# A change to a kernel

A Trainium2 kernel in Tile for eight cores. Each change is traced through the code before it is run; then its result is given, and at the end why.

## The inputs

From the reference program:

~~~python
D_MODEL = 1024
BATCH = 1
SEQ = 256
DEPTH = 1
N_HEADS = 8
HEAD_DIM = 64
ATTN_WIDTH = N_HEADS * HEAD_DIM
CONV_WIDTH = D_MODEL // 2
CONV_KERNEL = 31
MOBA_BLOCK = 256
MOBA_TOPK = 3
Q_CHUNK = 64
D_FF = 4 * D_MODEL
EPS = 1e-6
IN_COLS = 3 * ATTN_WIDTH + 2 * CONV_WIDTH + 2 * D_MODEL
kernel_name = "hybrid_moba_conformer_conv_block"
_drawn_inputs = setup_float32
def setup_float32(seed: int = 0) -> dict:
    key = jax.random.key(0)
    ks = jax.random.split(key, 20)
    n = jax.random.normal
    f = jnp.float32
    return {
        "x": n(ks[0], (BATCH, SEQ, D_MODEL), f),
        "g_mix": 1.0 + 0.02 * n(ks[1], (DEPTH, D_MODEL), f),
        "w_in": n(ks[2], (DEPTH, D_MODEL, IN_COLS), f) * D_MODEL ** -0.5,
        "b_glu": 0.02 * n(ks[3], (DEPTH, 2 * CONV_WIDTH), f),
        "w_dw": n(ks[4], (DEPTH, CONV_KERNEL, CONV_WIDTH), f) * CONV_KERNEL ** -0.5,
        "b_dw": 0.02 * n(ks[5], (DEPTH, CONV_WIDTH), f),
        "ln_g": 1.0 + 0.02 * n(ks[6], (DEPTH, CONV_WIDTH), f),
        "ln_b": 0.02 * n(ks[7], (DEPTH, CONV_WIDTH), f),
        "w_conv_pw": n(ks[8], (DEPTH, CONV_WIDTH, D_MODEL), f) * CONV_WIDTH ** -0.5,
        "b_conv_pw": 0.02 * n(ks[9], (DEPTH, D_MODEL), f),
        "w_attn_up": n(ks[10], (DEPTH, ATTN_WIDTH, D_MODEL), f) * ATTN_WIDTH ** -0.5,
        "w_out": n(ks[11], (DEPTH, D_MODEL, D_MODEL), f) * D_MODEL ** -0.5,
        "g_ffn": 1.0 + 0.02 * n(ks[12], (DEPTH, D_MODEL), f),
        "w_ff1": n(ks[13], (DEPTH, D_MODEL, D_FF), f) * D_MODEL ** -0.5,
        "w_ff2": n(ks[14], (DEPTH, D_FF, D_MODEL), f) * D_FF ** -0.5,
        "g_final": 1.0 + 0.02 * n(ks[15], (D_MODEL,), f),
    }
def setup_float32(seed=0):
    import zlib
    import numpy as np
    out = dict(_drawn_inputs(seed))
    spreads = {}
    factors = {'g_mix': 6.01,
     'b_glu': 8.0,
     'b_dw': 12.966,
     'ln_g': 26.14,
     'ln_b': 26.5,
     'b_conv_pw': 18.977,
     'g_ffn': 8.832,
     'g_final': 8.102}
    for name, (base, spread) in spreads.items():
        noise = np.random.default_rng([zlib.crc32(name.encode()), seed]).standard_normal(out[name].shape)
        drawn = base * np.exp(spread * noise) if base else spread * noise
        out[name] = __import__('jax').numpy.asarray(drawn.astype(out[name].dtype))
    for name, factor in factors.items():
        out[name] = (out[name] * factor).astype(out[name].dtype)
    return out
def setup_inputs():
    return {k: jnp.asarray(v).astype(jnp.bfloat16) for k, v in setup_float32(0).items()}
~~~

## The kernel

This version passes the check below.

~~~python
import concourse.bass as bass
from concourse import mybir
ALL = ("core_a", "core_b", "hbm")
A = mybir.AluOpType
F = mybir.ActivationFunctionType
E = mybir.EngineType
BF = mybir.dt.bfloat16
F32 = mybir.dt.float32
I32 = mybir.dt.int32
X = mybir.AxisListType.X
EPS = 1e-6
def input_shard_spec():
    return {
        "w_dw": (None, None, ALL),
        "b_dw": (None, ALL),
        "w_conv_pw": (None, None, ALL),
        "b_conv_pw": (None, ALL),
        "w_attn_up": (None, None, ALL),
        "w_out": (None, None, ALL),
        "g_ffn": (None, ALL),
        "w_ff1": (None, None, ALL),
        "w_ff2": (None, ALL, None),
    }
def kernel(tc, ins, outs):
    nc = tc.nc
    out = outs[0]
    v, s, g, pe, sp = nc.vector, nc.scalar, nc.gpsimd, nc.tensor, nc.sync
    G = [list(range(8))]
    with tc.sbuf_pool(name="sb", bufs=1) as P, tc.psum_pool(name="ps", bufs=7) as PP, tc.psum_pool(name="pw", bufs=1) as PW:
        def T(shape, dt=BF, name=None):
            return P.tile(shape, dt, name=name)
        def ps(shape, dt=F32):
            return PP.tile(shape, dt, name="bank", tag="bank")
        H = range(2)
        zmsg = [T([128, 38], I32, name=f"zmsg{t}") for t in H]
        zall = [T([128, 8, 38], I32, name=f"zall{t}") for t in H]
        omsg = [T([64, 128], name=f"omsg{t}") for t in H]
        oall = [T([128, 4, 128], name=f"oall{t}") for t in H]
        mmsg = [T([128, 128], name=f"mmsg{t}") for t in H]
        mall = [T([128, 8, 128], name=f"mall{t}") for t in H]
        xmsg = [T([128, 128], name=f"xmsg{t}") for t in H]
        xall = [T([128, 8, 128], name=f"xall{t}") for t in H]
        rmsg = T([128, 2, 128], name="rmsg")
        rall = T([128, 2, 128], name="rall")
        smsg = T([128, 2], I32, name="smsg")
        sall = T([128, 8, 2], I32, name="sall")
        part = [[T([128, 512], name=f"part{t}{n}") for n in H] for t in H]
        yall = [[T([128, 512], name=f"yall{t}{n}") for n in H] for t in H]
        fmsg = [T([64, 256], name=f"fmsg{t}") for t in H]
        fall = [T([64, 8, 256], name=f"fall{t}") for t in H]
        shared = zall + oall + mall + xall + [rall, sall] + yall[0] + yall[1] + fall
        x_sb = T([128, 2, 1024], name="x_sb")
        xin = ins["x"][0].rearrange("(t p) f -> p t f", p=128)
        w_in = ins["w_in"][0]
        wag = T([128, 8, 2, 64], name="wag")
        wqk = T([128, 8, 2, 64], name="wqk")
        wv = T([128, 8, 64], name="wv")
        wga = T([128, 8, 128], name="wga")
        wgc = T([128, 8, 128], name="wgc")
        prow = T([32, 128], name="prow")
        gmix = T([128, 8], name="gmix")
        gB = T([128, 512], name="gB")
        brow = T([128, 832], name="brow")
        wup = T([128, 4, 128], name="wup")
        wcv = T([128, 4, 128], name="wcv")
        wo = T([128, 8, 128], name="wo")
        xmy = T([128, 2, 128], name="xmy")
        w1 = T([128, 8, 512], name="w1")
        w2 = T([128, 4, 1024], name="w2")
        gfin = T([64, 256], name="gfin")
        warm_ps = PW.tile([128, 128], F32, name="warm")
        ones = T([128, 128], name="ones")
        ident = T([128, 128], name="ident")
        mask = T([128, 128], name="mask")
        def warm(n):
            for _ in range(n):
                pe.matmul(warm_ps[:], lhsT=ones[:], rhs=ones[:], start=True, stop=True)
        with tc.manual_schedule(engines={E.PE, E.Activation, E.DVE, E.Pool, E.SP}), \
                tc.collective(replica_groups=G, shared_outs=[a[:] for a in shared], sems=16) as cc:
            sm = list(cc.sems)
            s.dma_start(out=x_sb[:, 0], in_=xin[:, 0])
            s.dma_start(out=x_sb[:, 1], in_=xin[:, 1])
            pid = sp.partition_id()
            def cols(dst, c0, n):
                return sp.dma_start(out=dst, in_=w_in[:, bass.ds(pid * n + c0, n)].rearrange("(p j) d -> p j d", j=8))
            v.memset(ones[:], 1.0)
            v.memset(brow[:], 0.0)
            v.memset(ident[:], 0.0)
            v.memset(prow[:], 0.0)
            g.affine_select(out=ident[:], in_=ident[:], compare_op=A.not_equal, fill=1.0, base=0, pattern=[[-1, 128]], channel_multiplier=1)
            sp.dma_start(out=gmix[:], in_=ins["g_mix"][0].rearrange("(p j) -> p j", j=8))
            cols(wag[:, :, 0], 1536, 64)
            cols(wag[:, :, 1], 2048, 64)
            wdw = ins["w_dw"][0]
            g.dma_start(out=prow[0:15, :], in_=wdw[0:30, :].rearrange("(j two) c -> j (two c)", two=2))
            g.dma_start(out=prow[15:16, 0:64], in_=wdw[30:31, :])
            g.dma_start(out=prow[17:18, :], in_=ins["g_ffn"][0:1, :])
            bgl = ins["b_glu"].rearrange("o (s n) -> o s n", s=2)
            sp.dma_start(out=brow[0:1, 704:832].rearrange("o (s d) -> o s d", s=2), in_=bgl[:, :, bass.ds(pid * 64, 64)])
            sp.dma_start(out=prow[16:17, :].rearrange("o (s d) -> o s d", s=2), in_=bgl[:, :, bass.ds(pid * 64, 64)])
            cols(wqk[:, :, 0], 0, 64)
            cols(wqk[:, :, 1], 512, 64)
            cols(wv[:], 1024, 64)
            cols(wga[:], 2560, 128)
            sp.dma_start(out=brow[0:1, 0:64], in_=ins["b_dw"][0:1, :])
            sp.dma_start(out=brow[0:1, 64:192], in_=ins["b_conv_pw"][0:1, :])
            sp.dma_start(out=brow[0:1, 192:704], in_=ins["ln_b"][0:1, :])
            sp.dma_start(out=gB[:], in_=ins["ln_g"][0].unsqueeze(0).to_broadcast([128, 512]))
            cols(wgc[:], 3584, 128)
            sp.dma_start(out=wup[:], in_=ins["w_attn_up"][0].rearrange("(p c) n -> p c n", c=4))
            sp.dma_start(out=wcv[:], in_=ins["w_conv_pw"][0].rearrange("(p c) n -> p c n", c=4))
            sp.dma_start(out=wo[:], in_=ins["w_out"][0].rearrange("(p j) n -> p j n", j=8))
            sp.dma_start(out=xmy[:], in_=ins["x"][0].rearrange("(t p) f -> p t f", p=128)[:, :, bass.ds(pid * 128, 128)])
            w1v = ins["w_ff1"][0].rearrange("(p j) n -> p j n", j=8)
            w2v = ins["w_ff2"][0].rearrange("(m p) n -> p m n", p=128)
            def after(load, ins):
                tc.add_manual_dep(load.ins, ins.ins.name, mybir.DependencyInfo(mybir.DependencyClass.Sync, mybir.DependencyReason.DATA))
            def ld_w1(ins, *ii):
                for i in ii:
                    after(sp.dma_start(out=w1[:, 2 * i:2 * i + 2], in_=w1v[:, 2 * i:2 * i + 2]), ins)
            def ld_w2(ins, *ii):
                for i in ii:
                    after(sp.dma_start(out=w2[:, i], in_=w2v[:, i]), ins)
            def ld_gfin(ins):
                after(sp.dma_start(out=gfin[:], in_=ins_gf), ins)
            ins_gf = ins["g_final"].rearrange("(q f) -> q f", q=4).unsqueeze(0).to_broadcast([16, 4, 256])
            warm(42)
            zz = T([128, 288], name="zz")
            nhalf = T([128, 1], F32, name="nhalf")
            tiny = T([1, 1], F32, name="tiny")
            v.memset(nhalf[:], -0.5)
            v.memset(mask[:], 0.0)
            g.affine_select(out=mask[:], in_=mask[:], compare_op=A.is_ge, fill=-1e30, base=0, pattern=[[-1, 128]], channel_multiplier=1)
            s.activation(tiny[:], nhalf[0:1, :], F.Tanh)
            v.memset(zz[:], 0.0)
            ident2 = T([128, 128], name="ident2")
            i2 = T([128, 64], name="i2")
            half = T([128, 128], name="half")
            v.memset(half[:], 0.5)
            v.tensor_scalar(ident2[:], ident[:], 2.0, None, op0=A.mult)
            v.tensor_copy(i2[0:64], ident[0:64, 0:64])
            v.tensor_copy(i2[64:128], ident[64:128, 64:128])
            B = T([128, 16], F32, name="B")
            b4 = T([64, 16], F32, name="b4")
            selq = T([128, 4, 64], name="selq")
            rsel = T([128, 2, 64], name="rsel")
            bsum = T([64, 64], F32, name="bsum")
            rpad = T([128, 2, 384], name="rpad")
            def sel_consts():
                v.memset(selq[:], 0.0)
                v.tensor_reduce(B[:], ident[:].rearrange("k (r p) -> k p r", r=8), axis=X, op=A.add)
                for q in range(4):
                    v.tensor_copy(selq[:, q].rearrange("k (p q) -> k q p", q=4)[:, q], B[:])
                for h in H:
                    v.tensor_copy(rsel[:, h].rearrange("k (p q) -> k q p", q=4), ident[:].rearrange("k (q h p) -> k h q p", q=4, h=2)[:, h])
                v.tensor_reduce(b4[:], ident[0:64, 0:64].rearrange("k (p q) -> k p q", q=4), axis=X, op=A.add)
                v.tensor_copy(bsum[:].rearrange("k (p q) -> k p q", q=4), b4[:].unsqueeze(2).to_broadcast([64, 16, 4]))
            xT = T([128, 8, 256], name="xT")
            junk = T([128, 512], name="junk")
            junk2 = T([128, 512], F32, name="junk2")
            ms = T([128, 2, 2], F32, name="ms")
            mse = T([128, 2], F32, name="mse")
            r = T([128, 2], F32, name="r")
            dr = T([128, 2, 128], name="dr")
            gmixf = T([128, 8], F32, name="gmixf")
            hcol = T([128, 32], F32, name="hcol")
            wd = T([128, 16, 64], name="wd")
            def sq(t):
                s.activation(junk[:], x_sb[:, t, 0:512], F.Square, scale=1.0 / 32, accum_out=ms[:, t, 0:1])
                v.tensor_tensor_reduce(out=junk2[:], in0=x_sb[:, t, 512:1024], in1=x_sb[:, t, 512:1024], scale=1.0 / 1024, scalar=0.0, op0=A.mult, op1=A.add, accum_out=ms[:, t, 1:2])
            def rstd(t):
                v.tensor_scalar(mse[:, t:t + 1], ms[:, t, 0:1], ms[:, t, 1:2], EPS, op0=A.add, op1=A.add)
                g.tensor_tensor(r[:, t:t + 1], mse[:, t:t + 1], nhalf[:, 0:1], op=A.pow)
            pb, pa, pc = [None, None], [None, None], [None, None]
            def xt_mm(t):
                pc[t], pb[t], pa[t] = ps([128, 128]), ps([128, 3, 128]), ps([128, 4, 128])
                xv = x_sb[:, t].rearrange("p (f j) -> p j f", j=8)
                pe.matmul(pc[t][:], lhsT=xv[:, 4], rhs=dr[:, t], start=True, stop=True)
                for j in range(3):
                    pe.matmul(pb[t][:, j], lhsT=xv[:, 5 + j], rhs=dr[:, t], start=True, stop=True)
                for j in range(4):
                    pe.matmul(pa[t][:, j], lhsT=xv[:, j], rhs=dr[:, t], start=True, stop=True)
            def mkdr(t):
                v.tensor_scalar(dr[:, t], ident[:], r[:, t:t + 1], None, op0=A.mult)
            def ev4(t):
                ts = slice(t * 128, t * 128 + 128)
                for j in range(1, 4):
                    s.activation(xT[:, 4 + j, ts], pb[t][:, j - 1], F.Copy, scale=gmixf[:, 4 + j:5 + j])
                v.tensor_scalar(xT[:, 4, ts], pc[t][:], gmixf[:, 4:5], None, op0=A.mult)
            def evA(t):
                ts = slice(t * 128, t * 128 + 128)
                v.tensor_tensor(xT[:, 0:4, ts], pa[t][:], gmixf[:, 0:4].unsqueeze(2).to_broadcast([128, 4, 128]), op=A.mult)
            sq(0)
            rstd(0)
            sq(1)
            mkdr(0)
            rstd(1)
            v.tensor_copy(gmixf[:], gmix[:])
            xt_mm(0)
            pt = ps([128, 32], BF)
            pe.transpose(pt[:], prow[:], ident[0:32, 0:32])
            warm(10)
            ev4(0)
            mkdr(1)
            evA(0)
            s.activation(hcol[:], pt[:], F.Copy, scale=0.5)
            for h in H:
                hs = slice(8 * h, 8 * h + 8)
                g.tensor_tensor(wd[:, hs], i2[:].unsqueeze(1).to_broadcast([128, 8, 64]), hcol[:, hs].unsqueeze(2).to_broadcast([128, 8, 64]), op=A.mult)
            xt_mm(1)
            ev4(1)
            evA(1)
            KO = (4, 5, 6, 7, 0, 1, 2, 3)
            def proj(dst, w, t, swap=False, start=True):
                for i, j in enumerate(KO):
                    xs = xT[:, j, t * 128:t * 128 + 128]
                    if swap:
                        pe.matmul(dst, lhsT=xs, rhs=w(j), start=start and (i == 0), stop=(i == 7))
                    else:
                        pe.matmul(dst, lhsT=w(j), rhs=xs, start=start and (i == 0), stop=(i == 7))
            thg = T([64, 256], name="thg")
            qT = T([64, 256], name="qT")
            kT = T([64, 256], name="kT")
            vv = T([128, 2, 64], name="vv")
            pags, pqks, pzs, pvs, psss, ppts, pos = ([None, None] for _ in range(7))
            def pag(t):
                pags[t] = ps([128, 128])
                pe.matmul(pags[t][:], lhsT=brow[:, 704:832], rhs=ones[:], start=True, stop=False)
                proj(pags[t][:], lambda j: wag[:, j].rearrange("p a d -> p (a d)"), t, start=False)
            def glu_act(t):
                s.activation(thg[:, t * 128:t * 128 + 128], pags[t][64:128], F.Tanh, scale=0.5)
            def glu(t):
                ts = slice(t * 128, t * 128 + 128)
                v.scalar_tensor_tensor(zz[0:64, 30 + t * 128:158 + t * 128], thg[:, ts], 1.0, pags[t][0:64], op0=A.add, op1=A.mult)
                v.scalar_tensor_tensor(zz[64:128, 29 + t * 128:157 + t * 128], thg[:, ts], 1.0, pags[t][0:64], op0=A.add, op1=A.mult)
            def qk(t):
                pqks[t] = ps([128, 128])
                proj(pqks[t][:], lambda j: wqk[:, j].rearrange("p a d -> p (a d)"), t)
            def qev(t):
                s.activation(qT[:, t * 128:t * 128 + 128], pqks[t][0:64], F.Copy, scale=0.125)
            def kev(t):
                v.tensor_copy(kT[:, t * 128:t * 128 + 128], pqks[t][64:128])
            def conv(t):
                pzs[t] = pz = ps([128, 64])
                pe.matmul(pz[:], lhsT=ones[:], rhs=brow[:, 0:64], start=True, stop=False)
                for j in range(16):
                    pe.matmul(pz[:], lhsT=zz[:, t * 128 + 2 * j:t * 128 + 2 * j + 128], rhs=wd[:, j], start=False, stop=(j == 15))
            def zout(t):
                v.tensor_copy(zmsg[t][:, 0:32].bitcast(BF), pzs[t][:])
                last = v.bn_stats(zmsg[t][:, 32:38].bitcast(F32), pzs[t][:])
                cc.remote_dma_broadcast_einops(zall[t][:], zmsg[t][:], remote_sem=sm[t], repeat="R p f -> S p R f")
                cc.wait_inc(sm[t], 16, acquire=[zall[t][:]])
                return last
            def vproj(t):
                pvs[t] = ps([128, 64])
                proj(pvs[t][:], lambda j: wv[:, j], t, swap=True)
            def vev(t):
                s.activation(vv[:, t], pvs[t][:], F.Copy)
            nmx = T([128, 2], F32, name="nmx")
            sme = T([128, 2], F32, name="sme")
            rin = T([128, 2], F32, name="rin")
            pex = [T([128, 128 + 128 * t], name=f"pex{t}") for t in H]
            pno = [T([128, 128 + 128 * t], name=f"pno{t}") for t in H]
            pT = [T([128, 128 + 128 * t], name=f"pT{t}") for t in H]
            def score(t):
                n = 128 + 128 * t
                q = qT[:, t * 128:t * 128 + 128]
                psss[t] = pss = ps([128, n])
                if t:
                    pe.matmul(pss[:, 0:128], lhsT=q, rhs=kT[:, 0:128], start=True, stop=True)
                pe.matmul(pss[:, n - 128:n], lhsT=ident[:], rhs=mask[:], start=True, stop=False)
                pe.matmul(pss[:, n - 128:n], lhsT=q, rhs=kT[:, n - 128:n], start=False, stop=True)
            def smax(t):
                v.tensor_reduce(nmx[:, t:t + 1], psss[t][:], axis=X, op=A.max, negate=True)
            def sexp(t):
                s.activation(pex[t][:], psss[t][:], F.Exp, bias=nmx[:, t:t + 1], accum_out=sme[:, t:t + 1])
            def norm(t):
                v.reciprocal(rin[:, t:t + 1], sme[:, t:t + 1])
                v.tensor_scalar(pno[t][:], pex[t][:], rin[:, t:t + 1], None, op0=A.mult)
            def ptr(t):
                ppts[t] = ppt = ps([128, 128 + 128 * t], BF)
                for i in range(1 + t):
                    pe.transpose(ppt[:, 128 * i:128 * i + 128], pno[t][:, 128 * i:128 * i + 128], ident[:])
            def ptev(t):
                s.activation(pT[t][:], ppts[t][:], F.Copy)
            def pvm(t):
                pos[t] = po = ps([64, 128])
                for i in range(1 + t):
                    pe.matmul(po[:], lhsT=vv[:, i], rhs=pT[t][:, 128 * i:128 * i + 128], start=(i == 0), stop=(i == t))
            def oout(t):
                last = s.activation(omsg[t][:], pos[t][:], F.Copy)
                cc.remote_dma_broadcast_einops(oall[t][:], omsg[t][:], remote_sem=sm[2 + t], repeat="R (p c) f -> S (R p) c f", sizes={"p": 16})
                cc.wait_inc(sm[2 + t], 16, acquire=[oall[t][:]])
                return last
            thgate = [T([128, 2, 128], name=f"thgate{t}") for t in H]
            pgs = [None, None]
            def gates(t, i):
                if i == 0:
                    pgs[t] = ps([128, 2, 128])
                w = wgc if i else wga
                proj(pgs[t][:, i], lambda j: w[:, j], t)
            def gtanh(t):
                s.activation(thgate[t][:], pgs[t][:], F.Tanh, scale=0.5)
            zst = [T([128, 8, 6], F32, name=f"zst{t}") for t in H]
            mv = [T([128, 2], F32, name=f"mv{t}") for t in H]
            ve = T([128, 2], F32, name="ve")
            lr = T([128, 2], F32, name="lr")
            dl = [T([128, 128], name=f"dl{t}") for t in H]
            zg = [T([128, 512], name=f"zg{t}") for t in H]
            th = [T([128, 4, 128], name=f"th{t}") for t in H]
            cz = [T([128, 4, 128], name=f"cz{t}") for t in H]
            def ln_a(t):
                v.tensor_copy(zst[t][:], zall[t][:, :, 32:38].bitcast(F32))
                v.bn_aggr(mv[t][:], zst[t][:].rearrange("p r s -> p (r s)"))
                v.tensor_scalar(ve[:, t:t + 1], mv[t][:, 1:2], EPS, None, op0=A.add)
                g.tensor_tensor(lr[:, t:t + 1], ve[:, t:t + 1], nhalf[:], op=A.pow)
            def ln_b(t):
                v.scalar_tensor_tensor(zg[t][:].rearrange("p (r c) -> p r c", r=8), zall[t][:, :, 0:32].bitcast(BF), mv[t][:, 0:1],
                                       gB[:].rearrange("p (r c) -> p r c", r=8), op0=A.subtract, op1=A.mult)
            def ln_d(t):
                v.tensor_scalar(dl[t][:], ident[:], lr[:, t:t + 1], 0.5, op0=A.mult, op1=A.mult)
            pzts = [None, None]
            def ln_c(t):
                pzts[t] = pzt = [ps([128, 2, 128]) for _ in H]
                zv = zg[t][:].rearrange("p (f c) -> p c f", c=4)
                lb = brow[:, 192:704].rearrange("o (f c) -> o c f", c=4)
                for c in range(4):
                    d = pzt[c // 2][:, c % 2]
                    pe.matmul(d, lhsT=lb[:, c], rhs=half[:], start=True, stop=False)
                    pe.matmul(d, lhsT=zv[:, c], rhs=dl[t][:], start=False, stop=True)
            def silu(t):
                for h in H:
                    s.activation(th[t][:, 2 * h:2 * h + 2], pzts[t][h][:], F.Tanh)
                    v.scalar_tensor_tensor(cz[t][:, 2 * h:2 * h + 2], th[t][:, 2 * h:2 * h + 2], 1.0, pzts[t][h][:], op0=A.add, op1=A.mult)
            m0 = [T([128, 128], F32, name=f"m0{t}") for t in H]
            m1 = [T([128, 128], F32, name=f"m1{t}") for t in H]
            def branch_a(t):
                p = ps([128, 128])
                for c in range(4):
                    pe.matmul(p[:], lhsT=wup[:, c], rhs=oall[t][:, c], start=(c == 0), stop=(c == 3))
                v.scalar_tensor_tensor(m0[t][:], thgate[t][:, 0], 1.0, p[:], op0=A.add, op1=A.mult)
            def branch_c(t):
                p = ps([128, 128])
                pe.matmul(p[:], lhsT=brow[:, 64:192], rhs=ones[:], start=True, stop=False)
                for c in range(4):
                    pe.matmul(p[:], lhsT=wcv[:, c], rhs=cz[t][:, c], start=False, stop=(c == 3))
                v.scalar_tensor_tensor(m1[t][:], thgate[t][:, 1], 1.0, p[:], op0=A.add, op1=A.mult)
            def merge(t):
                last = v.tensor_tensor(mmsg[t][:], m0[t][:], m1[t][:], op=A.add)
                cc.remote_dma_broadcast_einops(mall[t][:], mmsg[t][:], remote_sem=sm[4 + t], repeat="R (p j) f -> S (R p) j f", sizes={"p": 16})
                cc.wait_inc(sm[4 + t], 16, acquire=[mall[t][:]])
                return last
            junk3 = T([128, 128], name="junk3")
            def x2(t):
                p = ps([128, 128])
                pe.matmul(p[:], lhsT=xmy[:, t], rhs=ident2[:], start=True, stop=False)
                for j in range(8):
                    pe.matmul(p[:], lhsT=wo[:, j], rhs=mall[t][:, j], start=False, stop=(j == 7))
                last = v.tensor_scalar(xmsg[t][:], p[:], hcol[:, 17:18], None, op0=A.mult)
                cc.remote_dma_broadcast_einops(xall[t][:], xmsg[t][:], remote_sem=sm[6 + t], repeat="R (p j) f -> S (R p) j f", sizes={"p": 16})
                cc.wait_inc(sm[6 + t], 16, acquire=[xall[t][:]])
                return last
            def x2rows(t):
                p = ps([128, 128])
                pe.matmul(p[:], lhsT=ident2[:], rhs=xmy[:, t], start=True, stop=False)
                for j in range(8):
                    pe.matmul(p[:], lhsT=mall[t][:, j], rhs=wo[:, j], start=False, stop=(j == 7))
                s.activation(rmsg[:, t], p[:], F.Copy, scale=0.5)
                s.activation(junk3[:], p[:], F.Square, scale=0.5, accum_out=smsg[:, t:t + 1].bitcast(F32))
            def rowex():
                cc.remote_dma_broadcast_einops(sall[:], smsg[:], remote_sem=sm[8], repeat="R p f -> S p R f")
                cc.wait_inc(sm[8], 16, acquire=[sall[:]])
                cc.remote_dma_broadcast_einops(rall[:].rearrange("p t c -> p (t c)"), rmsg[:].rearrange("p t c -> p (t c)"), remote_sem=sm[9], rearrange="R (S p) c -> S (R p) c", sizes={"p": 16})
                cc.wait_inc(sm[9], 16, acquire=[rall[:]])
            rl = [T([128, 4, 128], name=f"rl{t}") for t in H]
            aT = [T([128, 4, 128], name=f"aT{t}") for t in H]
            r2e = T([128, 2], F32, name="r2e")
            r2 = T([128, 2], F32, name="r2")
            def ff1(t):
                for h in H:
                    p = ps([128, 2, 128])
                    for m in H:
                        mm = 2 * h + m
                        for j in range(8):
                            pe.matmul(p[:, m], lhsT=w1[:, j, 128 * mm:128 * mm + 128], rhs=xall[t][:, j], start=(j == 0), stop=(j == 7))
                    hs = slice(2 * h, 2 * h + 2)
                    s.activation(rl[t][:, hs], p[:], F.Relu)
                    v.tensor_tensor(aT[t][:, hs], rl[t][:, hs], rl[t][:, hs], op=A.mult)
            def rstats():
                v.tensor_reduce(r2e[:], sall[:].bitcast(F32).rearrange("p r t -> p t r"), axis=X, op=A.add)
                v.tensor_scalar(r2e[:], r2e[:], 1.0 / 1024, EPS, op0=A.mult, op1=A.add)
                v.reciprocal(r2[:], r2e[:])
            def ff2(t, n):
                pp = [ps([128, 256]) for _ in H]
                for m in range(4):
                    for h in H:
                        pe.matmul(pp[h][:], lhsT=aT[t][:, m], rhs=w2[:, m, 512 * n + 256 * h:512 * n + 256 * h + 256], start=(m == 0), stop=(m == 3))
                s.activation(part[t][n][:, 0:256], pp[0][:], F.Copy, scale=r2[:, t:t + 1])
                v.tensor_scalar(part[t][n][:, 256:512], pp[1][:], r2[:, t:t + 1], None, op0=A.mult)
                sem = sm[10 + 2 * t + n]
                cc.remote_dma_broadcast_einops(yall[t][n][:], part[t][n][:], remote_sem=sem, rearrange="R (S p) c -> S (R p) c", sizes={"p": 16})
                cc.wait_inc(sem, 16, acquire=[yall[t][n][:]])
            fs = T([64, 2], F32, name="fs")
            fe = T([64, 2], F32, name="fe")
            fr = T([64, 2], F32, name="fr")
            pfi = [None, None]
            def resid(t):
                pfi[t] = ps([64, 256])
                for h in H:
                    pe.matmul(pfi[t][:], lhsT=rsel[:, h], rhs=rpad[:, t, 128 - 128 * h:384 - 128 * h] if h else rpad[:, t, 128:384], start=(h == 0), stop=False)
            def ysum(t, n):
                for q in H:
                    pe.matmul(pfi[t][:], lhsT=selq[:, 2 * n + q], rhs=yall[t][n][:, 256 * q:256 * q + 256], start=False, stop=(n == 1 and q == 1))
            def final(t):
                tt = slice(t, t + 1)
                s.activation(junk[0:64, 0:256], pfi[t][:], F.Square, scale=1.0 / 32, accum_out=fs[:, tt])
                pfs = ps([64, 1])
                pe.matmul(pfs[:], lhsT=bsum[:], rhs=fs[:, tt], start=True, stop=True)
                v.tensor_scalar(fe[:, tt], pfs[:], EPS, None, op0=A.add)
                g.tensor_tensor(fr[:, tt], fe[:, tt], nhalf[0:64], op=A.pow)
                v.scalar_tensor_tensor(fmsg[t][:], pfi[t][:], fr[:, tt], gfin[:], op0=A.mult, op1=A.mult)
                cc.remote_dma_broadcast_einops(fall[t][:], fmsg[t][:], remote_sem=sm[14 + t], repeat="R p f -> S p R f")
                cc.wait_inc(sm[14 + t], 16, acquire=[fall[t][:]])
            pag(0)
            glu_act(0)
            glu(0)
            qk(0)
            qev(0)
            pag(1)
            glu_act(1)
            glu(1)
            qk(1)
            qev(1)
            kev(0)
            conv(0)
            kev(1)
            zout(0)
            conv(1)
            z1 = zout(1)
            score(0)
            smax(0)
            sexp(0)
            vproj(0)
            vev(0)
            score(1)
            smax(1)
            sexp(1)
            vproj(1)
            vev(1)
            gates(0, 0)
            norm(0)
            ptr(0)
            ptev(0)
            norm(1)
            ptr(1)
            gates(0, 1)
            pvm(0)
            oout(0)
            ptev(1)
            ln_a(0)
            ln_b(0)
            gates(1, 0)
            pvm(1)
            o1 = oout(1)
            ln_a(1)
            gtanh(0)
            ln_d(0)
            ln_c(0)
            silu(0)
            ln_b(1)
            gates(1, 1)
            gtanh(1)
            branch_a(0)
            branch_c(0)
            ln_d(1)
            ln_c(1)
            e0 = merge(0)
            silu(1)
            branch_a(1)
            branch_c(1)
            e1 = merge(1)
            sel_consts()
            v.memset(rpad[:], 0.0)
            x2(0)
            x2rows(0)
            xx = x2(1)
            x2rows(1)
            rowex()
            ld_w1(z1, 0, 1)
            ld_w1(o1, 2, 3)
            ld_w2(e0, 0)
            ld_w2(e1, 1)
            ld_w2(xx, 2, 3)
            ld_gfin(xx)
            ff1(0)
            ff1(1)
            rstats()
            g.tensor_copy(rpad[:, :, 128:256], rall[:])
            ff2(0, 0)
            ff2(0, 1)
            ff2(1, 0)
            resid(0)
            resid(1)
            ff2(1, 1)
            ysum(0, 0)
            ysum(0, 1)
            ysum(1, 0)
            final(0)
            ysum(1, 1)
            final(1)
            for t in H:
                eng = sp if t else s
                eng.dma_start(out=out[0, 128 * t:128 * t + 128, :].rearrange("(R p) (q f) -> p q R f", R=8, q=4), in_=fall[t][:])
~~~

## The check

Each version is built for the chip and then run in the instruction-level simulator with its race detector on. The run must end, and the outputs must be finite and agree with the reference within bounds. A version can fail by a data race, a semaphore race, a deadlock, NaN or inf, wrong values, a read of memory that it has not written, or a refusal by the build. The simulator fills memory that was never written with NaN and refuses most reads of bytes that still belong to an earlier tile. Tile gives a tile its slot at its first write; tiles of one tag take their slots in the order in which the code first writes them, while other ready work may be reordered; a deadlock over slots is found when the kernel is built.

## Change 1, to the kernel above

~~~diff
--- before.py
+++ after.py
@@ -106,15 +106,14 @@
             sp.dma_start(out=brow[0:1, 64:192], in_=ins["b_conv_pw"][0:1, :])
             sp.dma_start(out=brow[0:1, 192:704], in_=ins["ln_b"][0:1, :])
             sp.dma_start(out=gB[:], in_=ins["ln_g"][0].unsqueeze(0).to_broadcast([128, 512]))
-            cols(wgc[:], 3584, 128)
-            sp.dma_start(out=wup[:], in_=ins["w_attn_up"][0].rearrange("(p c) n -> p c n", c=4))
-            sp.dma_start(out=wcv[:], in_=ins["w_conv_pw"][0].rearrange("(p c) n -> p c n", c=4))
-            sp.dma_start(out=wo[:], in_=ins["w_out"][0].rearrange("(p j) n -> p j n", j=8))
-            sp.dma_start(out=xmy[:], in_=ins["x"][0].rearrange("(t p) f -> p t f", p=128)[:, :, bass.ds(pid * 128, 128)])
             w1v = ins["w_ff1"][0].rearrange("(p j) n -> p j n", j=8)
             w2v = ins["w_ff2"][0].rearrange("(m p) n -> p m n", p=128)
             def after(load, ins):
                 tc.add_manual_dep(load.ins, ins.ins.name, mybir.DependencyInfo(mybir.DependencyClass.Sync, mybir.DependencyReason.DATA))
+            def ld(ins, dst, src):
+                after(sp.dma_start(out=dst, in_=src), ins)
+            def ld_wgc(ins):
+                after(cols(wgc[:], 3584, 128), ins)
             def ld_w1(ins, *ii):
                 for i in ii:
                     after(sp.dma_start(out=w1[:, 2 * i:2 * i + 2], in_=w1v[:, 2 * i:2 * i + 2]), ins)
@@ -146,11 +145,12 @@
             rsel = T([128, 2, 64], name="rsel")
             bsum = T([64, 64], F32, name="bsum")
             rpad = T([128, 2, 384], name="rpad")
+            v.memset(selq[:], 0.0)
+            v.tensor_reduce(B[:], ident[:].rearrange("k (r p) -> k p r", r=8), axis=X, op=A.add)
+            for q in range(4):
+                v.tensor_copy(selq[:, q].rearrange("k (p q) -> k q p", q=4)[:, q], B[:])
             def sel_consts():
-                v.memset(selq[:], 0.0)
-                v.tensor_reduce(B[:], ident[:].rearrange("k (r p) -> k p r", r=8), axis=X, op=A.add)
-                for q in range(4):
-                    v.tensor_copy(selq[:, q].rearrange("k (p q) -> k q p", q=4)[:, q], B[:])
+                v.memset(rpad[:], 0.0)
                 for h in H:
                     v.tensor_copy(rsel[:, h].rearrange("k (p q) -> k q p", q=4), ident[:].rearrange("k (q h p) -> k h q p", q=4, h=2)[:, h])
                 v.tensor_reduce(b4[:], ident[0:64, 0:64].rearrange("k (p q) -> k p q", q=4), axis=X, op=A.add)
@@ -185,6 +185,8 @@
             def ev4(t):
                 ts = slice(t * 128, t * 128 + 128)
                 for j in range(1, 4):
+                    if t == 0 and j == 2:
+                        s.activation(hcol[:], pt[:], F.Copy, scale=0.5)
                     s.activation(xT[:, 4 + j, ts], pb[t][:, j - 1], F.Copy, scale=gmixf[:, 4 + j:5 + j])
                 v.tensor_scalar(xT[:, 4, ts], pc[t][:], gmixf[:, 4:5], None, op0=A.mult)
             def evA(t):
@@ -203,10 +205,11 @@
             ev4(0)
             mkdr(1)
             evA(0)
-            s.activation(hcol[:], pt[:], F.Copy, scale=0.5)
-            for h in H:
-                hs = slice(8 * h, 8 * h + 8)
-                g.tensor_tensor(wd[:, hs], i2[:].unsqueeze(1).to_broadcast([128, 8, 64]), hcol[:, hs].unsqueeze(2).to_broadcast([128, 8, 64]), op=A.mult)
+            for h in range(4):
+                hs = slice(4 * h, 4 * h + 4)
+                g.tensor_tensor(wd[:, hs], i2[:].unsqueeze(1).to_broadcast([128, 4, 64]), hcol[:, hs].unsqueeze(2).to_broadcast([128, 4, 64]), op=A.mult)
+            gid = g.partition_id()
+            g.tensor_copy(xmy[:], x_sb[:, :, bass.ds(gid * 128, 128)])
             xt_mm(1)
             ev4(1)
             evA(1)
@@ -243,8 +246,9 @@
             def conv(t):
                 pzs[t] = pz = ps([128, 64])
                 pe.matmul(pz[:], lhsT=ones[:], rhs=brow[:, 0:64], start=True, stop=False)
-                for j in range(16):
-                    pe.matmul(pz[:], lhsT=zz[:, t * 128 + 2 * j:t * 128 + 2 * j + 128], rhs=wd[:, j], start=False, stop=(j == 15))
+                for j in range(15):
+                    pe.matmul(pz[:], lhsT=zz[:, t * 128 + 2 * j:t * 128 + 2 * j + 128], rhs=wd[:, j], start=False, stop=False)
+                pe.matmul(pz[:], lhsT=zz[0:64, t * 128 + 30:t * 128 + 158], rhs=wd[0:64, 15], start=False, stop=True)
             def zout(t):
                 v.tensor_copy(zmsg[t][:, 0:32].bitcast(BF), pzs[t][:])
                 last = v.bn_stats(zmsg[t][:, 32:38].bitcast(F32), pzs[t][:])
@@ -313,6 +317,7 @@
                 v.tensor_copy(zst[t][:], zall[t][:, :, 32:38].bitcast(F32))
                 v.bn_aggr(mv[t][:], zst[t][:].rearrange("p r s -> p (r s)"))
                 v.tensor_scalar(ve[:, t:t + 1], mv[t][:, 1:2], EPS, None, op0=A.add)
+            def ln_p(t):
                 g.tensor_tensor(lr[:, t:t + 1], ve[:, t:t + 1], nhalf[:], op=A.pow)
             def ln_b(t):
                 v.scalar_tensor_tensor(zg[t][:].rearrange("p (r c) -> p r c", r=8), zall[t][:, :, 0:32].bitcast(BF), mv[t][:, 0:1],
@@ -377,14 +382,13 @@
             r2e = T([128, 2], F32, name="r2e")
             r2 = T([128, 2], F32, name="r2")
             def ff1(t):
+                pp = [ps([128, 2, 128]) for _ in H]
+                order = [(j, m) for j in range(8) for m in range(4)] if t == 0 else [(j, m) for m in range(4) for j in range(8)]
+                for j, m in order:
+                    pe.matmul(pp[m // 2][:, m % 2], lhsT=w1[:, j, 128 * m:128 * m + 128], rhs=xall[t][:, j], start=(j == 0), stop=(j == 7))
                 for h in H:
-                    p = ps([128, 2, 128])
-                    for m in H:
-                        mm = 2 * h + m
-                        for j in range(8):
-                            pe.matmul(p[:, m], lhsT=w1[:, j, 128 * mm:128 * mm + 128], rhs=xall[t][:, j], start=(j == 0), stop=(j == 7))
                     hs = slice(2 * h, 2 * h + 2)
-                    s.activation(rl[t][:, hs], p[:], F.Relu)
+                    s.activation(rl[t][:, hs], pp[h][:], F.Relu)
                     v.tensor_tensor(aT[t][:, hs], rl[t][:, hs], rl[t][:, hs], op=A.mult)
             def rstats():
                 v.tensor_reduce(r2e[:], sall[:].bitcast(F32).rearrange("p r t -> p t r"), axis=X, op=A.add)
@@ -426,68 +430,73 @@
             glu(0)
             qk(0)
             qev(0)
+            kev(0)
             pag(1)
             glu_act(1)
-            glu(1)
-            qk(1)
-            qev(1)
-            kev(0)
             conv(0)
-            kev(1)
-            zout(0)
-            conv(1)
-            z1 = zout(1)
+            z0 = zout(0)
             score(0)
             smax(0)
             sexp(0)
             vproj(0)
             vev(0)
+            glu(1)
+            qk(1)
+            qev(1)
+            norm(0)
+            kev(1)
+            conv(1)
+            z1 = zout(1)
+            ptr(0)
+            ptev(0)
             score(1)
             smax(1)
+            pvm(0)
             sexp(1)
+            ln_a(0)
+            ln_p(0)
+            o0 = oout(0)
             vproj(1)
             vev(1)
             gates(0, 0)
-            norm(0)
-            ptr(0)
-            ptev(0)
+            ln_b(0)
             norm(1)
             ptr(1)
-            gates(0, 1)
-            pvm(0)
-            oout(0)
             ptev(1)
-            ln_a(0)
-            ln_b(0)
-            gates(1, 0)
-            pvm(1)
-            o1 = oout(1)
-            ln_a(1)
-            gtanh(0)
             ln_d(0)
             ln_c(0)
             silu(0)
-            ln_b(1)
-            gates(1, 1)
-            gtanh(1)
+            pvm(1)
+            ln_a(1)
+            ln_p(1)
+            o1 = oout(1)
+            gates(0, 1)
+            gtanh(0)
             branch_a(0)
             branch_c(0)
+            e0 = merge(0)
+            ln_b(1)
             ln_d(1)
             ln_c(1)
-            e0 = merge(0)
+            gates(1, 0)
+            gates(1, 1)
             silu(1)
+            gtanh(1)
             branch_a(1)
             branch_c(1)
+            x2(0)
             e1 = merge(1)
+            x2rows(0)
             sel_consts()
-            v.memset(rpad[:], 0.0)
-            x2(0)
-            x2rows(0)
             xx = x2(1)
             x2rows(1)
             rowex()
-            ld_w1(z1, 0, 1)
-            ld_w1(o1, 2, 3)
+            ld(z0, wup[:], ins["w_attn_up"][0].rearrange("(p c) n -> p c n", c=4))
+            ld_wgc(z0)
+            ld(z1, wcv[:], ins["w_conv_pw"][0].rearrange("(p c) n -> p c n", c=4))
+            ld(z1, wo[:], ins["w_out"][0].rearrange("(p j) n -> p j n", j=8))
+            ld_w1(o0, 0)
+            ld_w1(o1, 1, 2, 3)
             ld_w2(e0, 0)
             ld_w2(e1, 1)
             ld_w2(xx, 2, 3)
@@ -499,9 +508,9 @@
             ff2(0, 0)
             ff2(0, 1)
             ff2(1, 0)
+            ff2(1, 1)
             resid(0)
             resid(1)
-            ff2(1, 1)
             ysum(0, 0)
             ysum(0, 1)
             ysum(1, 0)
~~~

### Trace

1. Hunks in order.
- Loads of `wgc`, `wup`, `wcv`, `wo`, `xmy` leave the early SP list; helpers `ld` and `ld_wgc` appear.
- `selq` and `B` are built early; the `rpad` memset enters `sel_consts`.
- The `hcol` evacuation moves into `ev4(0)` at j == 2.
- `wd` is built in four quarters; `xmy` becomes a Pool copy out of `x_sb` at `gid * 128`.
- `conv` gets 15 full taps plus one 64-row tap.
- `ln_p` is split from `ln_a`.
- `ff1` takes both banks at once and runs j-outer for t = 0.
- The main sequence is reordered; the four weight loads return after `rowex()`.
- `ff2(1, 1)` moves ahead of `resid`.

2. `selq` early. `B` reduces `ident`, which `affine_select` fills earlier in the code. `selq`, `B` and `ident` are allocated above, and `ysum` still reads `selq` last. `rpad` is zeroed in `sel_consts()`, before `g.tensor_copy(rpad[:, :, 128:256], rall[:])` and `resid`. Nothing is lost.

3. `hcol` in `ev4`. Is `pt` defined when `ev4(0)` runs? `pt = ps([128, 32], BF)` and its transpose precede `warm(10)` and `ev4(0)`, so the closure finds it and PE has written it. ACT reads PSUM and writes SBUF, which is legal. The quarters cover hcol columns 0-3, 4-7, 8-11 and 12-15, so all 16 wd taps are written.

4. `xmy`. `x_sb[:, :, bass.ds(gid * 128, 128)]` has shape [128, 2, 128]; core 0 starts at 0 and core 7 at 896, ending at 1024. `x_sb` holds `x` as `(t p) f -> p t f`, the same view that the old DMA cut, so the values match. Both operands are SBUF, as Pool requires. Whether the builder wants a stated range for `gid` is not visible in these lines.

5. `conv(0)` now precedes `glu(1)`. Which zz bytes does it need? `glu(0)` writes rows 0-63 at columns 30-157 and rows 64-127 at 29-156. Full taps read j = 0: 0-127, j = 7: 14-141, j = 14: 28-155. The last tap reads rows 0-63 only, 30-157. The zero memset supplies the left edge. Dropping rows 64-127 of tap 15 removes only products with a zero weight, since `prow[15:16, 0:64]` leaves the other half of that row zero. For t = 1 the last tap ends at column 285, where `glu(1)` also ends. The conv change holds.

6. Attention order. `score(0)` needs `qev(0)` and `kev(0)`, both earlier. `score(1)` needs `kev(1)` and `qev(1)`, both earlier. `pvm(1)` follows `vev(1)` and `ptev(1)`. `ln_d` follows `ln_p` for both t. These reads have an earlier writer.

7. Banks. Seven slots serve the tag. Tiles 1-7 are pc, pb, pa, pt, then the second three; `pag(0)` takes the first slot released. Around `ln_c(0)` the tiles still held are `pgs[0]` and at most a few attention tiles, whose readers precede on ACT and DVE. `ff1(0)` takes two, `ff1(1)` two; each `ff2` takes two that are drained by the following copies. With `ff2(1, 1)` first, the two `resid` tiles are held only through `ysum` and `final`, which add one `pfs` at a time. No cycle of slots shows.

8. Weights. Who writes `wgc` before `gates(0, 1)`? That call runs `proj(pgs[t][:, i], lambda j: w[:, j], t)` with `w = wgc`, so `lhsT` is `wgc[:, 4]` first. The early `cols(wgc[:], 3584, 128)` is deleted. The only writer left is `after(cols(wgc[:], 3584, 128), ins)` inside `ld_wgc`, and `ld_wgc(z0)` stands after `rowex()`.

The definition alone emits nothing. The call comes after `gates(0, 1)`, `gates(1, 1)`, `branch_a`, `branch_c`, `x2` and `x2rows` have all been traced.

9. Could the builder still put the load first? Tile derives dependencies from the access history in traced order. A read with no earlier write gets no RAW edge; the later DMA gets a WAR edge, so it must wait for the matmuls. `manual_schedule` also keeps each engine's order. The `after(..., z0)` edge only makes the DMA wait for `zout(0)`; it gives no edge from DMA to matmul.

The same holds for `wup` in `branch_a(0)` (`lhsT=wup[:, c]`), `wcv` in `branch_c(0)`, and `wo` in `x2(0)`. By contrast `ld_w1`, `ld_w2` and `ld_gfin` stand before `ff1(0)`, `ff2` and `final`, so those remain properly fed. The first matmul of `gates(0, 1)` therefore reads a tile that nothing has written, on every core.

10. `ff1(0)`, with the new order (0,0), (0,1), (0,2), (0,3), (1,0), and so on to (7,3). `pp[0]` is 2 x 128 fp32, 1 KiB, one bank. Matmul (0,0) has `start`, writing columns 0-127. Matmul (0,1) has `start` in the same bank and quadrants. The Trainium skill's page on PSUM states that a first matmul clears the written-bits over the whole 2 KiB bank in the quadrants it writes, data excepted.

So (1,0), without `start`, finds clear bits on columns 0-127 and overwrites: the j = 0 product is lost. From (2,0) on it accumulates. `pp[1]` loses j = 0 for m = 2 in the same way. For t = 1 the order is m-outer, each group closes before the next starts, and the sums are complete. On a chip this second fault gives finite wrong values at t = 0, but much later than `gates(0, 1)`.

11. Weighing. Two faults are certain from the printed order: the read of `wgc` (then `wup`, `wcv`, `wo`) before its only write, and the interleaved groups of `ff1(0)`. The first is met earlier. Since a slot comes with the first write, the unfed read might also surface as a build deadlock between the matmul and its WAR-bound load, or as NaN; the direct reading is a read of memory never written. The forecast is a failure of that kind, with a deadlock as the main alternative and wrong values should the loads somehow be ordered first.

Verdict before the run: it reads memory that it has not written, or goes out of bounds (chance of passing: 3 in 100).

### Result

The version read memory that it had not written, or went out of bounds.

~~~text
concourse.bass_interp.WorkerFailure: Worker process crashed during simulation: 1 (exit code 1), 3 (exit code 1), 4 (exit code 1), 5 (exit code 1), 6 (exit code 1), 7 (exit code 1)
Worker 1 raised RuntimeError: Attempt to read data for sbuf tensor wgc_140 (id: 43) accessed memory that's uninitialized
(The other workers' errors are in this exception's `raised`, and on stderr.)
~~~

## Trying a fix

Step 8 found this fault: worker 1's `wgc_140` (id: 43) is the tile `wgc`, read by `gates(0, 1)` before `ld_wgc(z0)`. The repair traces that load, and those of `wup`, `wcv` and `wo`, right after `z1`. Step 10's lost j = 0 products are mended too.

~~~diff
--- before.py
+++ after.py
@@ -386,5 +386,5 @@
                 order = [(j, m) for j in range(8) for m in range(4)] if t == 0 else [(j, m) for m in range(4) for j in range(8)]
                 for j, m in order:
-                    pe.matmul(pp[m // 2][:, m % 2], lhsT=w1[:, j, 128 * m:128 * m + 128], rhs=xall[t][:, j], start=(j == 0), stop=(j == 7))
+                    pe.matmul(pp[m // 2][:, m % 2], lhsT=w1[:, j, 128 * m:128 * m + 128], rhs=xall[t][:, j], start=(j == 0 and (t == 1 or m % 2 == 0)), stop=(j == 7))
                 for h in H:
                     hs = slice(2 * h, 2 * h + 2)
@@ -448,4 +448,8 @@
             conv(1)
             z1 = zout(1)
+            ld(z0, wup[:], ins["w_attn_up"][0].rearrange("(p c) n -> p c n", c=4))
+            ld_wgc(z0)
+            ld(z1, wcv[:], ins["w_conv_pw"][0].rearrange("(p c) n -> p c n", c=4))
+            ld(z1, wo[:], ins["w_out"][0].rearrange("(p j) n -> p j n", j=8))
             ptr(0)
             ptev(0)
@@ -492,8 +496,4 @@
             x2rows(1)
             rowex()
-            ld(z0, wup[:], ins["w_attn_up"][0].rearrange("(p c) n -> p c n", c=4))
-            ld_wgc(z0)
-            ld(z1, wcv[:], ins["w_conv_pw"][0].rearrange("(p c) n -> p c n", c=4))
-            ld(z1, wo[:], ins["w_out"][0].rearrange("(p j) n -> p j n", j=8))
             ld_w1(o0, 0)
             ld_w1(o1, 1, 2, 3)
~~~

All four loads now precede their readers, so each first matmul waits for its DMA; the `after` edges make the DMAs wait for the earlier `z0` and `z1`, which closes no cycle. In `ff1(0)` the even m clears each bank once, and the odd m overwrites where bits are clear. The slot count is unchanged. The remaining risk is a later fault in the reordered exchanges, which the first read hid, or a rule against a group without its own start. Chance of passing: 85 in 100.

The patched version stopped with an error in the simulator.

~~~text
concourse.bass_interp.WorkerFailure: Worker process crashed during simulation: 1 (exit code 1), 2 (exit code 1), 3 (exit code 1), 4 (exit code 1), 5 (exit code 1), 6 (exit code 1), 7 (exit code 1), 8 (exit code 1)
Worker 1 raised RuntimeError: I-731: start=False matmul into bank_700 outside an open accumulation group in that PSUM bank (none started, already stopped, or the data belongs to another group): missing start=True?
(The other workers' errors are in this exception's `raised`, and on stderr.)
~~~

### A second try, on top of the first

The first fault is gone: no message names `wgc` any more. The first patch fell short in `ff1`. The message says that a `start=False` matmul entered `bank_700` outside an open group. The tile's printed line is not given, but it is likely `pp[0]` in `ff1(0)`: (j, m) = (7, 0) has `stop`, then (7, 1) writes columns 128-255 with `start` False. The condition `m % 2 == 0` left `stop=(j == 7)` on the even m as well as the odd. The written-bits would give the right sum, but the check refuses a `start=False` matmul outside an open group, while two interleaved starts in one bank lose j = 0. The j-outer order of change 1 can be given one bank for each m. Four tiles of `[128, 128]`, each with `start=(j == 0)`, supply that; an m-outer order would undo the change's purpose.

~~~diff
--- before.py
+++ after.py
@@ -383,11 +383,12 @@
             r2 = T([128, 2], F32, name="r2")
             def ff1(t):
-                pp = [ps([128, 2, 128]) for _ in H]
+                pp = [ps([128, 128]) for _ in range(4)]
                 order = [(j, m) for j in range(8) for m in range(4)] if t == 0 else [(j, m) for m in range(4) for j in range(8)]
                 for j, m in order:
-                    pe.matmul(pp[m // 2][:, m % 2], lhsT=w1[:, j, 128 * m:128 * m + 128], rhs=xall[t][:, j], start=(j == 0 and (t == 1 or m % 2 == 0)), stop=(j == 7))
+                    pe.matmul(pp[m][:], lhsT=w1[:, j, 128 * m:128 * m + 128], rhs=xall[t][:, j], start=(j == 0), stop=(j == 7))
                 for h in H:
                     hs = slice(2 * h, 2 * h + 2)
-                    s.activation(rl[t][:, hs], pp[h][:], F.Relu)
+                    for m in (2 * h, 2 * h + 1):
+                        s.activation(rl[t][:, m], pp[m][:], F.Relu)
                     v.tensor_tensor(aT[t][:, hs], rl[t][:, hs], rl[t][:, hs], op=A.mult)
             def rstats():
~~~

Each bank now holds one group with its own start, eight products and a stop, so neither the refusal nor the lost j = 0 can recur. `ff1(0)` holds four of seven slots; `ff1(1)` takes the other three, and its fourth waits for a Relu of `ff1(0)` that precedes on ACT, so no cycle arises. First writes follow tile order for both t. A later fault in the `ff2` or final exchange could still show. Chance of passing: 88 in 100.

The patched version passed the check.

The run confirms that the four loads now feed their readers and that four banks satisfy the group check; it was not run on a chip. The patch cures both faults and keeps the j-outer order for t = 0. It gives up two slots in `ff1(1)`, which is m-outer and could keep two `[128, 2, 128]` tiles, and two wider Relus per call become four. The moved loads were not tested alone in a passing run.

## Why change 1 failed

Tile takes dependencies from the access history in code order, so a load feeds only those readers that stand behind it. That the read was in `gates(0, 1)` is likely: the message gives only the tensor, and this is the tile's first use. In the passing kernel all four loads preceded their readers.

The second fault has its own rule. By the Trainium skill's page on PSUM a `start` clears the written-bits over the whole bank in its quadrants, so two groups that are open together there must not both use it. By the same page a single `start`, on the first matmul issued there, is enough for groups on disjoint columns. The first try did that but kept `stop=(j == 7)` on both m, and the simulator's group check refused it. The old `ff1` finished one m before the next began.

A chip would be harmed too: the matmuls would use whatever SBUF held in place of the weights (not run).

The trace in hindsight. The forecast was right, by the real cause. Steps 8 and 9 decided it and hold.

The result settles step 11's doubt: the late load gave an unwritten read, with no deadlock at build. Step 4 left the range of `gid` open; the failing version was built and began its run with that line, and the patched version passed with it.

Step 10's second fault is real by the skill page on PSUM, but no run showed its lost products: the failing run stopped before `ff1(0)`, and the first try had already changed the `start` flags. That try, with `stop=(j == 7)` still on both m, was refused by the simulator. The patched version has one group in each bank, for both t.

To carry over. When loads are moved behind a dependency helper, find each load's call, not its definition, and check that it stands in the code before the first reader of that tile. When the loop order over accumulation groups is changed, check that no two groups open in one PSUM bank and quadrant each use `start`; give each its own bank, or close one before the next opens, rather than only dropping a `start` while each keeps its own `stop`, which the simulator here refuses.
